# Finer-grained signalling between the routing matmuls, the one-hot masks and the first expert's gather

A Trainium2 kernel in raw Bass, reviewed for correctness before it was run.

## The reference

~~~python
import jax, jax.numpy as jnp
from jax import lax
import numpy as np
D_MODEL = 1024
BATCH = 1
SEQ = 256
DEPTH = 2
DEC_BATCH = 8
DEC_SEQ = 4
PAST_LEN = 256
PAGE_SIZE = 128
HEAD_DIM = 64
N_HEADS_A = D_MODEL // HEAD_DIM
MOBA_BLOCK = 256
MOBA_TOPK = 3
MOBA_QCHUNK = 128
DIL_GROUPS = ((128, 1), (512, 4), (2048, 16))
N_GROUPS_B = len(DIL_GROUPS)
N_HEADS_B = D_MODEL // (2 * HEAD_DIM)
W_MAX = max(w for w, _ in DIL_GROUPS)
ROT_DIM = HEAD_DIM // 4
ROPE_THETA = 500000.0
ATTN_SCALE = HEAD_DIM ** -0.5
D_FF = 2816
N_EXPERTS = 8
TOP_K = 2
D_FF_EXPERT = 3584
MOE_BLOCK = 128
N_A_LAYERS = DEPTH // 2
N_B_LAYERS = DEPTH - N_A_LAYERS
N_DENSE = (DEPTH + 1) // 2
N_MOE = DEPTH // 2
RMS_EPS = 1e-6
kernel_name = 'yoco_moba_dilated_moe_step'
def rmsnorm(x, g):
    xf = x.astype(jnp.float32)
    y = xf * lax.rsqrt(jnp.mean(xf * xf, axis=-1, keepdims=True) + RMS_EPS)
    return (y * g.astype(jnp.float32)).astype(x.dtype)
def rope(x, pos):
    half = ROT_DIM // 2
    inv = ROPE_THETA ** (-2.0 * jnp.arange(half, dtype=jnp.float32) / ROT_DIM)
    ang = pos.astype(jnp.float32)[:, None] * inv[None, :]
    shp = (pos.shape[0],) + (1,) * (x.ndim - 3) + (half,)
    cos = jnp.cos(ang).reshape(shp)
    sin = jnp.sin(ang).reshape(shp)
    xf = x.astype(jnp.float32)
    x1 = xf[..., :half]
    x2 = xf[..., half:ROT_DIM]
    return jnp.concatenate([x1 * cos - x2 * sin, x2 * cos + x1 * sin, xf[..., ROT_DIM:]], axis=-1).astype(x.dtype)
def swiglu(x, w_gu, w_down):
    g, u = jnp.split(x @ w_gu, 2, axis=-1)
    return (jax.nn.silu(g) * u) @ w_down
def moe_ffn(x, w_router, w_gu, w_down):
    n, d = x.shape
    logits = jnp.einsum('nd,de->ne', x, w_router, preferred_element_type=jnp.float32)
    top_val, top_idx = lax.top_k(logits, TOP_K)
    gates = jax.nn.softmax(top_val, axis=-1).astype(x.dtype)
    a = n * TOP_K
    e_flat = top_idx.reshape(-1)
    tok_flat = jnp.arange(a, dtype=jnp.int32) // TOP_K
    order = jnp.argsort(e_flat)
    e_sorted = e_flat[order]
    counts = jnp.bincount(e_flat, length=N_EXPERTS)
    starts = jnp.cumsum(counts) - counts
    padded = (counts + MOE_BLOCK - 1) // MOE_BLOCK * MOE_BLOCK
    pends = jnp.cumsum(padded)
    pstarts = pends - padded
    dest = pstarts[e_sorted] + (jnp.arange(a) - starts[e_sorted])
    n_blocks = -(-a // MOE_BLOCK) + N_EXPERTS
    slot_tok = jnp.full((n_blocks * MOE_BLOCK,), n, jnp.int32).at[dest].set(tok_flat[order])
    block_exp = jnp.clip(jnp.searchsorted(pends, jnp.arange(n_blocks) * MOE_BLOCK, side='right'), 0, N_EXPERTS - 1)
    x_pad = jnp.concatenate([x, jnp.zeros((1, d), x.dtype)], axis=0)
    def run_block(args):
        toks, e = args
        return swiglu(x_pad[toks], w_gu[e], w_down[e])
    out = lax.map(run_block, (slot_tok.reshape(n_blocks, MOE_BLOCK), block_exp)).reshape(-1, d)
    dest_orig = jnp.zeros_like(dest).at[order].set(dest)
    return jnp.sum(out[dest_orig].reshape(n, TOP_K, d) * gates[..., None], axis=1)
def a_qkv(x, pos, norm_g, w_qkv, qn, kn):
    n, t, _ = x.shape
    qkv = (rmsnorm(x, norm_g) @ w_qkv).reshape(n, t, 3, N_HEADS_A, HEAD_DIM)
    q = rope(rmsnorm(qkv[:, :, 0], qn), pos)
    k = rope(rmsnorm(qkv[:, :, 1], kn), pos)
    return q, k, qkv[:, :, 2]
def moba_one(q, k_seq, v_seq, q_start):
    qc, h, dh = q.shape
    nblk = k_seq.shape[0] // MOBA_BLOCK
    kb = k_seq.reshape(nblk, MOBA_BLOCK, h, dh)
    vb = v_seq.reshape(nblk, MOBA_BLOCK, h, dh)
    k_mean = jnp.mean(kb.astype(jnp.float32), axis=1)
    own = q_start // MOBA_BLOCK
    gate = jnp.einsum('qhd,nhd->qhn', q.astype(jnp.float32), k_mean)
    gate = jnp.where((jnp.arange(nblk) < own)[None, None, :], gate, -jnp.inf)
    n_sel = min(MOBA_TOPK, nblk)
    _, sel = lax.top_k(gate, n_sel)
    sel_ok = sel < own
    hid = jnp.arange(h)[None, :, None]
    k_sel = kb.transpose(2, 0, 1, 3)[hid, sel]
    v_sel = vb.transpose(2, 0, 1, 3)[hid, sel]
    s_sel = jnp.einsum('qhd,qhjkd->qhjk', q, k_sel, preferred_element_type=jnp.float32) * ATTN_SCALE
    s_sel = jnp.where(sel_ok[..., None], s_sel, -jnp.inf).reshape(qc, h, n_sel * MOBA_BLOCK)
    k_own = lax.dynamic_slice_in_dim(k_seq, own * MOBA_BLOCK, MOBA_BLOCK, axis=0)
    v_own = lax.dynamic_slice_in_dim(v_seq, own * MOBA_BLOCK, MOBA_BLOCK, axis=0)
    s_own = jnp.einsum('qhd,khd->qhk', q, k_own, preferred_element_type=jnp.float32) * ATTN_SCALE
    kpos = own * MOBA_BLOCK + jnp.arange(MOBA_BLOCK)
    qpos = q_start + jnp.arange(qc)
    s_own = jnp.where((kpos[None, :] <= qpos[:, None])[:, None, :], s_own, -jnp.inf)
    p = jax.nn.softmax(jnp.concatenate([s_sel, s_own], axis=-1), axis=-1).astype(v_seq.dtype)
    n_k = n_sel * MOBA_BLOCK
    o = jnp.einsum('qhk,qhkd->qhd', p[..., :n_k], v_sel.reshape(qc, h, n_k, dh))
    return o + jnp.einsum('qhk,khd->qhd', p[..., n_k:], v_own)
def moba_prompt(q, k, v):
    b, s, h, dh = q.shape
    pad = (-s) % MOBA_BLOCK
    kp = jnp.pad(k, ((0, 0), (0, pad), (0, 0), (0, 0)))
    vp = jnp.pad(v, ((0, 0), (0, pad), (0, 0), (0, 0)))
    qc = min(MOBA_QCHUNK, s)
    nc = s // qc
    def one(i):
        bi = i // nc
        start = (i % nc) * qc
        q_c = lax.dynamic_slice_in_dim(q[bi], start, qc, axis=0)
        return moba_one(q_c, kp[bi], vp[bi], start)
    return lax.map(one, jnp.arange(b * nc)).reshape(b, s, h, dh)
def moba_sample(q, k_new, v_new, pool_k, pool_v, page_table):
    nb, ns, h, dh = q.shape
    past = page_table.shape[1] * pool_k.shape[1]
    pad = (-(past + ns)) % MOBA_BLOCK
    def one(args):
        q_b, kn, vn, pages = args
        kseq = jnp.concatenate([pool_k[pages].reshape(past, h, dh).astype(kn.dtype), kn, jnp.zeros((pad, h, dh), kn.dtype)], axis=0)
        vseq = jnp.concatenate([pool_v[pages].reshape(past, h, dh).astype(vn.dtype), vn, jnp.zeros((pad, h, dh), vn.dtype)], axis=0)
        return moba_one(q_b, kseq, vseq, past)
    return lax.map(one, (q, k_new, v_new, page_table))
def shared_kv(x, pos, norm_g, w_kv, kn):
    n, t, _ = x.shape
    kv = (rmsnorm(x, norm_g) @ w_kv).reshape(n, t, 2, N_HEADS_B, HEAD_DIM)
    return rope(rmsnorm(kv[:, :, 0], kn), pos), kv[:, :, 1]
def b_query(x, pos, norm_g, w_q, qn):
    n, t, _ = x.shape
    q = (rmsnorm(x, norm_g) @ w_q).reshape(n, t, N_GROUPS_B, N_HEADS_B, HEAD_DIM)
    return rope(rmsnorm(q, qn), pos)
def dilated_prompt(q, k, v, dilation, span):
    b, s, h, dh = q.shape
    l = s // dilation
    nb = -(-l // span)
    lp = nb * span
    def strided(x):
        return x.reshape(b, l, dilation, h, dh).transpose(0, 2, 1, 3, 4)
    qs = jnp.pad(strided(q), ((0, 0), (0, 0), (0, lp - l), (0, 0), (0, 0))).reshape(b, dilation, nb, span, h, dh)
    def band(x):
        xp = jnp.pad(strided(x), ((0, 0), (0, 0), (span, lp - l), (0, 0), (0, 0)))
        prev = xp[:, :, :lp].reshape(b, dilation, nb, span, h, dh)
        cur = xp[:, :, span:].reshape(b, dilation, nb, span, h, dh)
        return jnp.concatenate([prev, cur], axis=3)
    kb, vb = band(k), band(v)
    sc = jnp.einsum('bdnqhc,bdnkhc->bdnhqk', qs, kb, preferred_element_type=jnp.float32) * ATTN_SCALE
    qa = jnp.arange(span)[:, None]
    kbi = jnp.arange(2 * span)[None, :]
    dist = qa - kbi + span
    m_k = jnp.arange(nb)[:, None, None] * span + kbi[None] - span
    mask = ((dist >= 0) & (dist <= span))[None] & (m_k >= 0)
    sc = jnp.where(mask[None, None, :, None], sc, -jnp.inf)
    lse = jax.nn.logsumexp(sc, axis=-1)
    p = jnp.exp(sc - lse[..., None]).astype(v.dtype)
    o = jnp.einsum('bdnhqk,bdnkhc->bdnqhc', p, vb)
    o = o.reshape(b, dilation, lp, h, dh)[:, :, :l].transpose(0, 2, 1, 3, 4).reshape(b, s, h, dh)
    lse = lse.transpose(0, 1, 2, 4, 3).reshape(b, dilation, lp, h)[:, :, :l].transpose(0, 2, 1, 3).reshape(b, s, h)
    return o, lse
def dilated_sample(q, k_ctx, v_ctx, dilation, span):
    qn = q.shape[1]
    w_buf = k_ctx.shape[1] - qn
    idx = w_buf + jnp.arange(qn)[:, None] - jnp.arange(span + 1)[None, :] * dilation
    valid = idx >= 0
    idxc = jnp.maximum(idx, 0)
    ks = k_ctx[:, idxc]
    vs = v_ctx[:, idxc]
    sc = jnp.einsum('nqhc,nqjhc->nqhj', q, ks, preferred_element_type=jnp.float32) * ATTN_SCALE
    sc = jnp.where(valid[None, :, None, :], sc, -jnp.inf)
    lse = jax.nn.logsumexp(sc, axis=-1)
    p = jnp.exp(sc - lse[..., None]).astype(v_ctx.dtype)
    return jnp.einsum('nqhj,nqjhc->nqhc', p, vs), lse
def merge_groups(outs, lses):
    w = jax.nn.softmax(jnp.stack(lses, axis=0), axis=0)
    o = jnp.sum(w[..., None] * jnp.stack(outs, axis=0).astype(jnp.float32), axis=0)
    return o.astype(outs[0].dtype)
def setup_inputs(seed: int = 0) -> dict:
    key = jax.random.key(seed)
    ks = jax.random.split(key, 32)
    n_pages = PAST_LEN // PAGE_SIZE
    n_used = DEC_BATCH * n_pages
    n_phys = n_used + n_used // 4
    w_buf = min(W_MAX, PAST_LEN)
    def nrm(k, shape, scale=1.0):
        return jax.random.normal(k, shape, jnp.float32) * scale
    def gain(k, shape):
        return 1.0 + 0.1 * jax.random.normal(k, shape, jnp.float32)
    return {
        'x_prompt': nrm(ks[0], (BATCH, SEQ, D_MODEL)),
        'x_sample': nrm(ks[1], (DEC_BATCH, DEC_SEQ, D_MODEL)),
        'cache_a_k': nrm(ks[2], (N_A_LAYERS, n_phys, PAGE_SIZE, N_HEADS_A, HEAD_DIM)),
        'cache_a_v': nrm(ks[3], (N_A_LAYERS, n_phys, PAGE_SIZE, N_HEADS_A, HEAD_DIM)),
        'cache_b_k': nrm(ks[4], (DEC_BATCH, w_buf, N_HEADS_B, HEAD_DIM)),
        'cache_b_v': nrm(ks[5], (DEC_BATCH, w_buf, N_HEADS_B, HEAD_DIM)),
        'page_table': jax.random.permutation(ks[6], n_phys)[:n_used].reshape(DEC_BATCH, n_pages).astype(jnp.int32),
        'norm_attn_a': gain(ks[7], (N_A_LAYERS, D_MODEL)),
        'w_qkv_a': nrm(ks[8], (N_A_LAYERS, D_MODEL, 3 * N_HEADS_A * HEAD_DIM), D_MODEL ** -0.5),
        'qnorm_a': gain(ks[9], (N_A_LAYERS, HEAD_DIM)),
        'knorm_a': gain(ks[10], (N_A_LAYERS, HEAD_DIM)),
        'w_o_a': nrm(ks[11], (N_A_LAYERS, N_HEADS_A * HEAD_DIM, D_MODEL), (N_HEADS_A * HEAD_DIM) ** -0.5),
        'norm_kv_b': gain(ks[12], (D_MODEL,)),
        'w_kv_b': nrm(ks[13], (D_MODEL, 2 * N_HEADS_B * HEAD_DIM), D_MODEL ** -0.5),
        'knorm_b': gain(ks[14], (HEAD_DIM,)),
        'norm_attn_b': gain(ks[15], (N_B_LAYERS, D_MODEL)),
        'w_q_b': nrm(ks[16], (N_B_LAYERS, D_MODEL, N_GROUPS_B * N_HEADS_B * HEAD_DIM), D_MODEL ** -0.5),
        'qnorm_b': gain(ks[17], (N_B_LAYERS, HEAD_DIM)),
        'w_o_b': nrm(ks[18], (N_B_LAYERS, N_HEADS_B * HEAD_DIM, D_MODEL), (N_HEADS_B * HEAD_DIM) ** -0.5),
        'norm_ffn': gain(ks[19], (DEPTH, D_MODEL)),
        'w_gu_dense': nrm(ks[20], (N_DENSE, D_MODEL, 2 * D_FF), D_MODEL ** -0.5),
        'w_down_dense': nrm(ks[21], (N_DENSE, D_FF, D_MODEL), D_FF ** -0.5),
        'w_router': nrm(ks[22], (N_MOE, D_MODEL, N_EXPERTS), D_MODEL ** -0.5),
        'w_gu_moe': nrm(ks[23], (N_MOE, N_EXPERTS, D_MODEL, 2 * D_FF_EXPERT), D_MODEL ** -0.5),
        'w_down_moe': nrm(ks[24], (N_MOE, N_EXPERTS, D_FF_EXPERT, D_MODEL), D_FF_EXPERT ** -0.5),
    }
def reference(x_prompt, x_sample, cache_a_k, cache_a_v, cache_b_k, cache_b_v, page_table,
              norm_attn_a, w_qkv_a, qnorm_a, knorm_a, w_o_a,
              norm_kv_b, w_kv_b, knorm_b, norm_attn_b, w_q_b, qnorm_b, w_o_b,
              norm_ffn, w_gu_dense, w_down_dense, w_router, w_gu_moe, w_down_moe):
    b, s, d = x_prompt.shape
    nb, ns, _ = x_sample.shape
    past = page_table.shape[1] * cache_a_k.shape[2]
    pos_p = jnp.arange(s)
    pos_s = past + jnp.arange(ns)
    xp, xs = x_prompt, x_sample
    ak_p, av_p, ak_s, av_s = [], [], [], []
    for l in range(DEPTH):
        if l < N_A_LAYERS:
            qp, kp, vp = a_qkv(xp, pos_p, norm_attn_a[l], w_qkv_a[l], qnorm_a[l], knorm_a[l])
            qs, ks_, vs_ = a_qkv(xs, pos_s, norm_attn_a[l], w_qkv_a[l], qnorm_a[l], knorm_a[l])
            op = moba_prompt(qp, kp, vp)
            os_ = moba_sample(qs, ks_, vs_, cache_a_k[l], cache_a_v[l], page_table)
            xp = xp + op.reshape(b, s, -1) @ w_o_a[l]
            xs = xs + os_.reshape(nb, ns, -1) @ w_o_a[l]
            ak_p.append(kp)
            av_p.append(vp)
            ak_s.append(ks_)
            av_s.append(vs_)
        else:
            j = l - N_A_LAYERS
            qp = b_query(xp, pos_p, norm_attn_b[j], w_q_b[j], qnorm_b[j])
            qs = b_query(xs, pos_s, norm_attn_b[j], w_q_b[j], qnorm_b[j])
            outs_p, lses_p, outs_s, lses_s = [], [], [], []
            for g, (win, dil) in enumerate(DIL_GROUPS):
                o_g, l_g = dilated_prompt(qp[:, :, g], kb_p, vb_p, dil, win // dil)
                outs_p.append(o_g)
                lses_p.append(l_g)
                o_g, l_g = dilated_sample(qs[:, :, g], k_ctx, v_ctx, dil, win // dil)
                outs_s.append(o_g)
                lses_s.append(l_g)
            xp = xp + merge_groups(outs_p, lses_p).reshape(b, s, -1) @ w_o_b[j]
            xs = xs + merge_groups(outs_s, lses_s).reshape(nb, ns, -1) @ w_o_b[j]
        tok = jnp.concatenate([xp.reshape(-1, d), xs.reshape(-1, d)], axis=0)
        h = rmsnorm(tok, norm_ffn[l])
        if l % 2 == 0:
            f = swiglu(h, w_gu_dense[l // 2], w_down_dense[l // 2])
        else:
            f = moe_ffn(h, w_router[l // 2], w_gu_moe[l // 2], w_down_moe[l // 2])
        tok = tok + f
        xp = tok[:b * s].reshape(b, s, d)
        xs = tok[b * s:].reshape(nb, ns, d)
        if l == N_A_LAYERS - 1:
            kb_p, vb_p = shared_kv(xp, pos_p, norm_kv_b, w_kv_b, knorm_b)
            kb_s, vb_s = shared_kv(xs, pos_s, norm_kv_b, w_kv_b, knorm_b)
            k_ctx = jnp.concatenate([cache_b_k.astype(kb_s.dtype), kb_s], axis=1)
            v_ctx = jnp.concatenate([cache_b_v.astype(vb_s.dtype), vb_s], axis=1)
    keep = min(W_MAX, s)
    a_k_prompt = jnp.stack(ak_p, axis=0)
    a_v_prompt = jnp.stack(av_p, axis=0)
    a_k_sample = jnp.stack(ak_s, axis=0)
    a_v_sample = jnp.stack(av_s, axis=0)
    b_k_prompt = kb_p[:, s - keep:]
    b_v_prompt = vb_p[:, s - keep:]
    return (xp, xs, a_k_prompt, a_v_prompt, b_k_prompt, b_v_prompt, a_k_sample, a_v_sample, kb_s, vb_s)
_drawn_inputs = setup_inputs
def setup_inputs(seed=0):
    import zlib
    import numpy as np
    out = dict(_drawn_inputs(seed))
    spreads = {}
    factors = {}
    for name, (base, spread) in spreads.items():
        noise = np.random.default_rng([zlib.crc32(name.encode()), seed]).standard_normal(out[name].shape)
        drawn = base * np.exp(spread * noise) if base else spread * noise
        out[name] = __import__('jax').numpy.asarray(drawn.astype(out[name].dtype))
    for name, factor in factors.items():
        out[name] = (out[name] * factor).astype(out[name].dtype)
    return out
~~~

## The kernel before

This version passed the check below.

Parts that the change does not touch are left out, as marked.

~~~python
import concourse.bass as bass
from concourse import mybir
from contextlib import ExitStack
F32 = mybir.dt.float32
F32R = mybir.dt.float32r
I32 = mybir.dt.int32
ALU = mybir.AluOpType
ACT = mybir.ActivationFunctionType
AXX = mybir.AxisListType.X
AXXY = mybir.AxisListType.XY
P = 128
D = 1024
KD = D // P
SEQ = 256
NSEQ, QLEN = 8, 4
NSAMP = NSEQ * QLEN
T = SEQ + NSAMP
PAST = 256
PAGE = 128
NPHYS = 20
DH = 64
HA, HB, GB = 16, 8, 3
FF = 2816
KF = FF // P
NE = 8
FE = 3584
KE = FE // P
SCALE = DH ** -0.5
EPS = 1e-6
NEG = -1e30
TB = [(0, P), (P, P), (2 * P, NSAMP)]
PIECE = 2048
RAW = 6
RING = 12
SPL = 3
QKV_P, WO_P, GU_P, DN_P, KV_P, QB_P, WOB_P = 12, 4, 22, 16, 4, 6, 2
PRE = QKV_P + WO_P + GU_P + DN_P + KV_P + QB_P + WOB_P
CAP, NG = 96, 3
HALF_W = (512, 384)
EXP_GU = 32
DN_CHUNKS = [2] * 12 + [1] * 4
EXP_DN = len(DN_CHUNKS)
PER = EXP_GU + EXP_DN
EXP_SIZE = [2048] * 16 + [1536] * 16 + [1024 * c for c in DN_CHUNKS]
EXP_AT = [sum(EXP_SIZE[:q]) for q in range(PER + 1)]
OVER = 5
CONST = {}
_at = 0
for _name, _n in (("ident", P), ("headsum", 32), ("headspread", P), ("featsum", P), ("cos", T), ("sin", T), ("before", P),
                  ("ones", P), ("slots", P), ("expert", NE * 3), ("over", 2 * NE * 2), ("row0", 3 * NE), ("extra", NE), ("fold", NE),
                  ("g_attn_a", KD), ("g_ffn0", KD), ("g_kv", KD), ("g_attn_b", KD), ("g_ffn1", KD),
                  ("qn_a", 1), ("kn_a", 1), ("qn_b", 1), ("kn_b", 1), ("eps", 1)):
    CONST[_name] = (_at, _at + _n)
    _at += _n
NCONST = _at
MASK_A = 384 + 2 * NSAMP
REGION = 98176
MASK_B = GB * 384 + 2 * GB * T
NBLK = NE + OVER
P_, S_ = "p", "s"
PARTNER = [*range(8, 16), *range(0, 8), *range(16, 32)]
UNITS_A = [(P_, 0), (S_, 0), (P_, 1), (S_, 1), (P_, 2), (S_, 2), (P_, 3), (P_, 4), (P_, 5), (S_, 3), (P_, 6), (P_, 7)]
UNITS_B = [(P_, 0), (S_, 0), (P_, 1), (S_, 1), (P_, 2), (P_, 3)]
# ... lines 64 to 69 left out
def build_program(nc, io):
    ctx = ExitStack()
    with ctx:
        def sb(name, shape, dt=F32):
            return ctx.enter_context(nc.sbuf_tensor(name, shape, dt))
        named = {}
        def sem(name):
            if name not in named:
                named[name] = ctx.enter_context(nc.semaphore(name))
# ... lines 79 to 88 left out
        def at(name, off, shape, dt=F32):
# ... lines 90 to 93 left out
            return nc.alloc_sbuf_tensor_at(name, shape, dt, offset=base + off)
        def con(name, rows=P):
            a, b = CONST[name]
            return cst[0:rows, a:b]
# ... lines 98 to 136 left out
        KS, VS, RS = 4 * 4 * T, 4 * 1024, 4 * PIECE
        A = attention("a", HA, 1, MASK_A, dict(
# ... lines 139 to 141 left out
        B = attention("b", HB, GB, MASK_B, dict(
# ... lines 143 to 153 left out
        V_BANKS = (4, 6)
# ... lines 155 to 190 left out
        am = at("am", 78848, [P, NG, 512])
        pm = at("pm", 86016, [P, 3, P])
        xgs = at("xgs", 89088, [P, D])
        out_toks = at("out_toks", 73728, [P, D])
# ... lines 195 to 198 left out
        FIRST_BANKS = (5, 0)
        HN_BANK, X_BANK = (0, 1, 2, 3, 4, 6), (1, 2, 3, 4, 6, 7)
        sel = at("sel", 93696, [P, 12, 3 * NE])
        pslot = at("pslot", 94848, [P, 3, NE])
        gslot = at("gslot", 94944, [P, 3, NE])
        rowf = at("rowf", 93184, [P, 4, 3])
# ... lines 205 to 209 left out
        h_rows = nc.dram_tensor("h_rows", (NBLK + 1, CAP, D), F32, kind="Internal").ap()
        o_rows = nc.dram_tensor("o_rows", (NBLK + 1, CAP, D), F32, kind="Internal").ap()
# ... lines 212 to 216 left out
        T_E, T_H, T_N = 0, OVER + 1, 2 * OVER + 2
        pgt = sb("pgt", [1, 2 * NSEQ], I32)
        qs = sb("qs", [P, 2])
        psum = ctx.enter_context(nc.psum_tensor("psum", [P, 8, 512], F32))
# ... lines 221 to 223 left out
        W = []
# ... lines 225 to 266 left out
        NORMS = dict(norm_a=0, norm_f=1, norm_b=2, norm_b2=3)
        NORM_BANK = dict(norm_a=7, norm_f=3, norm_b=7)
        def norm_count(tag, k):
            return KD * NORMS[tag] + k + 1
        P_WO = QKV_P
        P_GU = P_WO + WO_P
        P_DN = P_GU + GU_P
        P_WOB = PRE - WOB_P
# ... lines 275 to 421 left out
        def _(eng):
# ... lines 423 to 427 left out
            def cosine(b, r):
                eng.wait_ge(sem(f"gained_{b['tag']}"), r + 1)
                nc.gpsimd.tensor_tensor(b["dest"][r], b["gained"][r % 4], con("cos"), ALU.mult).then_inc(sem(f"waved_{b['tag']}"), 1)
            def sine(b, r):
                eng.wait_ge(sem(f"shuffled_{b['tag']}"), r + 1)
                nc.gpsimd.tensor_tensor(sq[:, 5 + r % 3], sq[:, 5 + r % 3], con("sin"), ALU.mult).then_inc(sem(f"waved_{b['tag']}"), 1)
            def store_keys(b, out):
                k0 = 8 if b is A else 0
# ... lines 436 to 557 left out
        def _(eng):
# ... lines 559 to 561 left out
            def norm_sum(tag, k):
                if k < KD // 2:
                    eng.wait_ge(sem("norm_squared"), k + 1)
                else:
                    eng.wait_ge(sem("x_squared"), k - KD // 2 + 1)
                ins = nc.tensor.matmul(ps[7][:, 0:T], con("featsum"), sq[:, k], start=k == 0, stop=k == KD - 1)
                if k == KD - 1:
                    ins.then_inc(sem("norm_summed"), 1)
            def norm_total(tag, added):
                eng.wait_ge(sem("norm_added"), added)
                nc.tensor.matmul(ps[NORM_BANK[tag]][:, 0:T], con("featsum"), sq[:, 0], start=True, stop=True).then_inc(sem("norm_summed"), 1)
            def first_tile():
                eng.wait_ge(hi_ready, 1)
# ... lines 575 to 583 left out
            def project(b, tiles, sources):
                nrot, nt = b["nrot"], b["nrot"] + b["nv"]
                fresh = set()
                for m in range(nt + 2):
# ... lines 588 to 612 left out
                    if m % 4 == 0 and 1 <= m // 4 <= nrot // 4:
# ... lines 614 to 617 left out
                        for c in range(4):
                            ins = nc.tensor.matmul(ps[4][32 * c:32 * c + 32, 0:T], con("headsum"), sq[:, (4 * g + c) % 5], start=True, stop=True)
                        ins.then_inc(sem(f"head_summed_{b['tag']}"), 1)
                    if m % 2 == 1 and 0 <= m - 7 < nrot:
# ... lines 622 to 631 left out
            def turn_values(b, v):
# ... lines 633 to 638 left out
                for t0, n in TB:
                    ins = nc.tensor.transpose(ps[V_BANKS[v % 2]][0:n, t0:t0 + P], b["vT"][:, v, t0:t0 + n], con("ident"))
                ins.then_inc(sem(f"vtok_turned_{tg}"), 1)
            def attend(b):
# ... lines 643 to 681 left out
                def turn_probs(k, kind):
# ... lines 683 to 696 left out
                    for c in range(2):
                        nc.tensor.transpose(bank[:, c * P:(c + 1) * P], p[:, c * P:(c + 1) * P], con("ident"))
                    w = P if kind == P_ else NSAMP
                    nc.tensor.transpose(bank[0:w, 2 * P:3 * P], p[:, 2 * P:2 * P + w], con("ident")).then_inc(sem(f"pt_turned_{tg}"), 1)
                def pair_values(ks, j):
                    eng.wait_ge(sem(f"pt_copied_{tg}"), ks[1] + 1)
# ... lines 703 to 715 left out
                def sample_values(k, z):
# ... lines 717 to 725 left out
                    for s in range(4):
# ... lines 727 to 733 left out
                        ins.then_inc(sem(f"spv_done_{tg}"), 1)
                pick = con("ident").rearrange("p (j s h q) -> p s h j q", j=4, s=4, h=2)
                def pick_rows(z):
                    eng.wait_ge(sem("so_scaled"), b["z0"] + z + 1)
# ... lines 738 to 807 left out
            for k in range(KD):
                eng.wait_ge(sem("norm_lo_ready"), norm_count("norm_f", k))
                for t in range(4):
                    slot, c = (P_GU + t // 2) % SPL, (k * 2 + t % 2) * P
                    ins = three(ps[4 + t][:, 0:T], whi[:, slot, c:c + P], wlo[:, slot, c:c + P], hh[:, k], hl[:, k], k == 0, k == KD - 1)
                    if k == KD - 1:
                        ins.then_inc(tile_sem(tiles_gu, t), 1)
            norm_total("norm_f", KD - 1)
            for i in range(1, GU_P // 2):
                for part in range(2):
                    pc = P_GU + 2 * i + part
                    take(pc)
                    if i >= 2 and part == 0:
                        eng.wait_ge(sem("gated"), 2 * (i - 1))
                    if i == 1 and part == 1:
                        eng.wait_ge(sem("norm_root"), NORMS["norm_f"] + 1)
                    for s in range(2):
                        bank = ps[4 * ((i + 1) % 2) + 2 * part + s]
                        for k in range(KD):
                            c = (k * 2 + s) * P
                            ins = three(bank[:, 0:T], whi[:, pc % SPL, c:c + P], wlo[:, pc % SPL, c:c + P], hh[:, k], hl[:, k],
                                        k == 0, k == KD - 1)
                        ins.then_inc(tile_sem(tiles_gu, 4 * i + 2 * part + s), 1)
            for m in range(KD):
                for part in range(2):
                    pc = P_DN + 2 * m + part
                    take(pc)
                    if m < 4 and part == 0:
                        if m == 0:
                            eng.wait_ge(sem("gated"), KF - 2)
                    elif part == 0:
                        eng.wait_ge(sem("added_dn"), m - 3)
                    for k in range(11):
                        kk = 11 * part + k
                        if m == 0:
                            eng.wait_ge(sem("act_lo"), kk + 1)
                        ins = three(ps[m % 4][:, 0:T], whi[:, pc % SPL, k * P:(k + 1) * P], wlo[:, pc % SPL, k * P:(k + 1) * P],
                                    gh[:, kk], gl[:, kk], kk == 0, kk == KF - 1)
                    ins.then_inc(pieces_used, 1)
            project(B, tiles_b, lambda m: ("norm_b2", hh2, hl2) if 4 <= m < 16 else ("norm_b", hh, hl))
            attend(B)
            residual(P_WOB, tiles_wob, "wob", B)
            def turn_rows(src, bank, i):
                half, c = i % 2, i // 2
                t0, w = TB[c]
                for u in range(4):
                    ins = nc.tensor.transpose(ps[bank][0:w, u * P:(u + 1) * P], src[:, 4 * half + u, t0:t0 + w], con("ident"))
                return ins
            def turn_gained(i):
                if i == 0:
                    eng.wait_ge(sem("x_gained"), KD)
                turn_rows(hn, HN_BANK[i], i).then_inc(sem("gained_turned"), 1)
            def turn_raw(i):
                eng.wait_ge(sem("rows_ready"), (2, 3, 4, 5, 6, 6)[i])
                if i == 5:
                    eng.wait_ge(sem("route_ready"), 1)
                turn_rows(xT, X_BANK[i], i).then_inc(sem("x_turned"), 1)
            router(1)
            turn_gained(0)
            turn_gained(1)
            eng.wait_ge(sem("logits_copied"), 1)
            for c, (t0, w) in enumerate(TB):
                ins = nc.tensor.matmul(ps[7][0:w, 8 * c:8 * c + 8], lg[:, t0:t0 + w], con("fold"), start=True, stop=True)
            ins.then_inc(sem("logits_turned"), 1)
            eng.wait_ge(sem("row_added"), KD - 1)
            for c, (t0, w) in enumerate(TB):
                ins = nc.tensor.matmul(ps[5][0:w, c:c + 1], sq[:, 0, t0:t0 + w], con("ones")[:, 0:1], start=True, stop=True)
            ins.then_inc(sem("rows_summed"), 1)
            for i in range(2, 6):
                turn_gained(i)
            eng.wait_ge(sem("chosen"), 1)
            for c, (t0, w) in enumerate(TB):
                for d in range(c + 1):
                    wd = TB[d][1]
                    tri = con("before" if d == c else "ones", wd)[:, 0:w]
                    ins = nc.tensor.matmul(ps[7][0:w, 32 + 8 * c:40 + 8 * c], tri, sel[0:wd, 0, 8 * d:8 * d + 8], start=d == 0, stop=d == c)
            for d in range(3):
                wd = TB[d][1]
                ins = nc.tensor.matmul(ps[7][:, 56:64], con("ones", wd), sel[0:wd, 0, 8 * d:8 * d + 8], start=d == 0, stop=d == 2)
            ins.then_inc(sem("placed"), 1)
            turn_raw(0)
            turn_raw(1)
            def scatter():
                eng.wait_ge(sem("pmt_copied"), NG)
                eng.wait_ge(sem("last_copied"), 2)
                for c, (t0, w) in enumerate(TB):
                    if c == 2:
                        eng.wait_ge(sem("y_added"), 2)
                    for r in range(NG):
                        for j in range(4):
                            row = slice(32 * j, 32 * j + 32)
                            ins = nc.tensor.matmul(ps[j + 4 * (c % 2)][0:w, 0:256], pmt4[row, r, t0:t0 + w],
                                                   out_rows[row, r, :], start=r == 0, stop=r == NG - 1)
                    ins.then_inc(sem("scattered"), 1)
            def one_hot_turn(r):
                if r == 0:
                    eng.wait_ge(sem("one_hot"), 2)
                if r == 2:
                    eng.wait_ge(sem("pmt_copied"), 1)
                for c, (t0, w) in enumerate(TB):
                    ins = nc.tensor.transpose(ps[(6, 7, 6)[r]][:, t0:t0 + w], pm4[0:w, c, r, :], con("ident", w)[:, 0:w])
                ins.then_inc(sem("one_hot_turned"), 1)
            def gather():
                eng.wait_ge(sem("one_hot"), 1)
                for c, (t0, w) in enumerate(TB):
                    eng.wait_ge(sem("rows_ready"), 2 * c + 2)
                    for r in range(NG):
                        for j in range(4):
                            ins = nc.tensor.matmul(ps[FIRST_BANKS[r // 2]][32 * j:32 * j + 32, 256 * (r % 2):256 * (r % 2) + 256],
                                                   pm[0:w, c, 32 * r:32 * r + 32], htok[0:w, c, 256 * j:256 * j + 256],
                                                   start=c == 0 and r != 1, stop=c == 2, skip_group_check=r < 2)
                ins.then_inc(sem("rows_gathered"), 1)
            def take_expert(n, q):
                before = PRE // RAW if q % RING < RAW else 0
                eng.wait_ge(exp_loaded[q % RING], 16 * (PER // RING) * n + 16 * (before + q // RING + 1))
            def gate_or_up(n, q):
                half, part, k = q // 16, q // 8 % 2, q % 8
                wd = HALF_W[half]
                take_expert(n, q)
                for r in range(NG):
                    for j in range(4):
                        ins = nc.tensor.matmul(ps[NG * part + r][32 * j:32 * j + 32, 0:wd], xg[:, r, 32 * k:32 * k + 32],
                                               wexp[:, q % RING, wd * j:wd * j + wd], start=k == 0, stop=k == KD - 1)
                ins.then_inc(pieces_used, 1)
            def expert_begin(n):
                eng.wait_ge(sem("xg_ready"), n + 1)
                for q in range(8):
                    gate_or_up(n, q)
            def expert(n, last=False):
                for q in range(8, EXP_GU):
                    if q == 8:
                        eng.wait_ge(sem("x_rows"), 6)
                    if q == 16:
                        eng.wait_ge(sem("silu_done"), 6 * n + NG)
                    if q == 24:
                        eng.wait_ge(sem("gated_up"), 6 * n + NG)
                    gate_or_up(n, q)
                    if last and q == 8:
                        eng.wait_ge(sem("out_copied"), n + 1)
                        one_hot_turn(0)
                        one_hot_turn(1)
                    if last and q == 11:
                        one_hot_turn(2)
                kk = 0
                for dq in range(EXP_DN):
                    q = EXP_GU + dq
                    take_expert(n, q)
                    if dq == 0:
                        eng.wait_ge(sem("act_ready"), 6 * n + NG)
                        eng.wait_ge(sem("out_copied"), n + 1)
                        if last:
                            eng.wait_ge(sem("pmt_copied"), NG)
                    for k in range(DN_CHUNKS[dq]):
                        if kk == 16:
                            eng.wait_ge(sem("act_ready"), 6 * n + 2 * NG)
                        for r in range(NG):
                            for j in range(4):
                                ins = nc.tensor.matmul(ps[6 + r // 2][32 * j:32 * j + 32, 256 * (r % 2):256 * (r % 2) + 256], act[:, r, 32 * kk:32 * kk + 32],
                                                       wexp[:, q % RING, k * D + 256 * j:k * D + 256 * j + 256],
                                                       start=kk == 0 and r != 1, stop=kk == KE - 1, skip_group_check=r < 2)
                        kk += 1
                    ins.then_inc(pieces_used, 1)
            gather()
            for i in range(2, 6):
                turn_raw(i)
            eng.wait_ge(sem("x_rows"), 2)
            expert_begin(0)
            for n in range(NE - 1):
                expert(n)
                expert_begin(n + 1)
            eng.wait_ge(sem("route_ready"), 3)
            over = eng.value_load(tab[0:1, T_N:T_N + 1], min_val=0, max_val=OVER)
            with eng.If(over == 0):
                expert(NE - 1, last=True)
                scatter()
            with eng.Else():
                with eng.Fori(0, OVER) as t:
                    expert(t + NE - 1)
                    expert_begin(t + NE)
                expert(OVER + NE - 1, last=True)
                scatter()
        @block.scalar
        def _(eng):
            eng.wait_ge(sem("gains_loaded"), 16)
            done = [0]
            def split_upto(p):
                while done[0] <= min(p, PRE - 1):
                    src = W[done[0]]
                    split_hi(eng, done[0], src.shape[1] * src.shape[2])
                    done[0] += 1
            eps = con("eps")
            def square(tag, k, add_tag=None):
                if add_tag:
# ... lines 1001 to 1188 left out
            nc.scalar.activation(mst[:, 0:2, 1], ps[5][:, 0:2], ACT.Sqrt, bias=eps, scale=1.0 / D)
            nc.scalar.activation(mst[0:NSAMP, 2, 1:2], ps[5][0:NSAMP, 2:3], ACT.Sqrt, bias=con("eps", NSAMP), scale=1.0 / D).then_inc(sem("column_ready"), 1)
            eng.wait_ge(sem("row_factor"), 1)
            for i in range(6):
# ... lines 1193 to 1251 left out
        def _(eng):
# ... lines 1253 to 1264 left out
            V = nc.vector
# ... lines 1266 to 1453 left out
                        if t >= 4:
                            eng.wait_ge(sem("gated"), t - 3)
                        V.tensor_tensor(gate_s[:, t % 4], ps[4 * ((i + 1) % 2) + s][:, 0:T], rs[:, 0], ALU.mult).then_inc(sem("gate_normed"), 1)
                    split_upto(P_GU + 2 * i + 3)
                    for s in range(2):
                        t = 2 * i + s
                        eng.wait_ge(tile_sem(tiles_gu, 4 * i + 2 + s), tile_count(tiles_gu, 4 * i + 2 + s))
                        if t >= 4:
                            eng.wait_ge(sem("act_lo"), t - 3)
                        V.tensor_tensor(gate_u[:, t % 4], ps[4 * ((i + 1) % 2) + 2 + s][:, 0:T], rs[:, 0], ALU.mult).then_inc(sem("up_normed"), 1)
                        eng.wait_ge(sem("silued"), t + 1)
                        eng.wait_ge(sem("up_normed"), t + 1)
                        V.tensor_tensor(gate_u[:, t % 4], gate_s[:, t % 4], gate_u[:, t % 4], ALU.mult).then_inc(sem("gated"), 1)
                if i >= 1:
                    for s in range(2):
                        t = 2 * (i - 1) + s
                        eng.wait_ge(sem("act_hi"), t + 1)
                        V.tensor_tensor(gl[:, t], gate_u[:, t % 4], gh[:, t].bitcast(F32), ALU.subtract).then_inc(sem("act_lo"), 1)
            for m in range(KD):
                split_upto(P_DN + 2 * m + 3)
                eng.wait_ge(pieces_used, P_DN + 2 * m + 2)
                add_tile(m, "dn")
                norm_gain("norm_b", "g_kv", m)
                norm_lo("norm_b", m, hh, hl)
            eng.wait_ge(sem("norm_lo_ready"), norm_count("norm_b", KD - 1))
            for k in range(KD):
                norm_gain("norm_b2", "g_attn_b", k)
            for k in range(KD):
                norm_lo("norm_b2", k, hh2, hl2)
            project(B, tiles_b)
            attend(B)
            split_upto(PRE - 1)
            eng.wait_ge(sem("router_loaded"), 16)
            g1 = CONST["g_ffn1"][0]
            chain(V.memset(rwg[:, :, :], 0.0))
            V.tensor_tensor(rwg[:, :, 0:NE], rw[:, :, :], cst[:, g1:g1 + KD].unsqueeze(2).to_broadcast([P, KD, NE]), ALU.mult).then_inc(sem("router_scaled"), 1)
            V.memset(pslot[:, :, :], 0.0)
            V.memset(ovf[:, 1, :], 1.0)
            V.memset(tabf[:, :], NE - 1.0)
            V.memset(sel[:, :, :], 0.0)
            chain(V.memset(mst[:, :, :], 1.0))
            V.memset(mst[:, :, 0], 0.0).then_inc(sem("mst_ready"), 1)
            for m in range(KD):
                eng.wait_ge(tile_sem(tiles_wob, m), tile_count(tiles_wob, m))
                add_tile(m, "wob")
                V.tensor_scalar(hn[:, m], xT[:, m], cst[:, g1 + m:g1 + m + 1], None, ALU.mult).then_inc(sem("x_gained"), 1)
            def s3(i, rows=P):
                return sel[0:rows, i, :].rearrange("p (c e) -> p c e", e=NE)
            def bc(col):
                return mst[:, :, col:col + 1].to_broadcast([P, 3, NE])
            iota = con("expert").rearrange("p (c e) -> p c e", e=NE)
            def first_max(src, top, onehot):
                chain(V.tensor_reduce(mst[:, :, top], s3(src), AXX, ALU.max))
                chain(V.tensor_tensor(s3(2), s3(src), bc(top), ALU.is_ge))
                chain(V.scalar_tensor_tensor(out=s3(3), in0=s3(2), scalar=-64.0, in1=iota, op0=ALU.mult, op1=ALU.add))
                chain(V.tensor_reduce(mst[:, :, 7], s3(3), AXX, ALU.min))
                chain(V.tensor_tensor(s3(onehot), s3(3), bc(7), ALU.is_equal))
            eng.wait_ge(sem("logits_turned"), 1)
            V.tensor_copy(sel[:, 1, 0:16], ps[7][:, 0:16])
            chain(V.tensor_copy(sel[0:NSAMP, 1, 16:24], ps[7][0:NSAMP, 16:24]))
            first_max(1, 5, 4)
            eng.wait_ge(sem("column_ready"), 1)
            V.reciprocal(mst[:, :, 2], mst[:, :, 1]).then_inc(sem("row_factor"), 1)
            chain(V.scalar_tensor_tensor(out=s3(7), in0=s3(4), scalar=-3.0e38, in1=s3(1), op0=ALU.mult, op1=ALU.add))
            first_max(7, 6, 5)
            V.tensor_tensor(sel[:, 0, 0:16], sel[:, 4, 0:16], sel[:, 5, 0:16], ALU.add)
            V.tensor_tensor(sel[0:NSAMP, 0, 16:24], sel[0:NSAMP, 4, 16:24], sel[0:NSAMP, 5, 16:24], ALU.add).then_inc(sem("chosen"), 1)
            eng.wait_ge(sem("row_factor"), 1)
            eng.wait_ge(sem("chosen"), 1)
            eng.wait_ge(sem("placed"), 1)
            for c, (t0, w) in enumerate(TB):
                ins = V.scalar_tensor_tensor(out=pslot[0:w, c, 0:NE], in0=ps[7][0:w, 32 + 8 * c:40 + 8 * c], scalar=1.0,
                                             in1=sel[0:w, 0, 8 * c:8 * c + 8], op0=ALU.add, op1=ALU.mult)
            chain(ins)
            def one_hot(e):
                for c, (t0, w) in enumerate(TB):
                    ins = V.tensor_scalar(pm[0:w, c, :], con("slots", w), pslot[0:w, c, e:e + 1], None, ALU.is_equal)
                ins.then_inc(sem("one_hot"), 1)
            def one_hot_last():
                for c, (t0, w) in enumerate(TB):
                    for r in range(NG):
                        ins = V.tensor_scalar(pm4[0:w, c, r, :].rearrange("p (j s) -> p j s", j=4),
                                              con("slots", w)[:, 32 * r:32 * r + 32].unsqueeze(1).to_broadcast([w, 4, 32]),
                                              pslot[0:w, c, NE - 1:NE], None, ALU.is_equal)
                ins.then_inc(sem("one_hot"), 1)
            def add_mixed(j, c):
                w = TB[c][1]
                ins = V.scalar_tensor_tensor(out=xtok[0:w, c, :], in0=mixed[j][0:w, c, :], scalar=mst[0:w, c, 6 + j:7 + j], in1=xtok[0:w, c, :],
                                             op0=ALU.mult, op1=ALU.add)
                if c == 2:
                    chain(ins)
            def add_rows(i):
                c, half = i // 2, i % 2
                w = TB[c][1]
                if i == 0:
                    eng.wait_ge(sem("route_ready"), 4)
                eng.wait_ge(sem("scattered"), c + 1)
                y = xtok[0:w, c, 512 * half:512 * half + 512].rearrange("p (j d) -> p j d", j=2)
                src = psum[0:w, 4 * (c % 2) + 2 * half:4 * (c % 2) + 2 * half + 2, 0:256]
                V.scalar_tensor_tensor(out=y, in0=src, scalar=gslot[0:w, c, NE - 1:NE], in1=y, op0=ALU.mult, op1=ALU.add)\
                    .then_inc(sem("y_added"), 1)
            one_hot(0)
            chain(V.tensor_tensor(mst[:, :, 3], mst[:, :, 6], mst[:, :, 5], ALU.subtract))
            V.tensor_tensor(mst[:, :, 3], mst[:, :, 3], mst[:, :, 2], ALU.mult).then_inc(sem("mst_ready"), 1)
            ov = lambda i: ovf[:, i, :]
            ovb = CONST["over"][0]
            ov_e, ov_b = cst[:, ovb:ovb + 16], cst[:, ovb + 16:ovb + 32]
            cnt = ps[7][:, 56:64].unsqueeze(2).to_broadcast([P, NE, 2])
            V.tensor_tensor(ov(0).rearrange("p (e b) -> p e b", b=2), cnt, ov_b.rearrange("p (e b) -> p e b", b=2), ALU.is_gt).then_inc(sem("route_ready"), 1)
            eng.wait_ge(sem("rows_gathered"), 1)
            V.transpose(xg[:, 0:2, :].rearrange("p r n -> p (r n)"), ps[FIRST_BANKS[0]][:, 0:512])
            V.transpose(xg[:, 2, :], ps[FIRST_BANKS[1]][:, 0:256]).then_inc(sem("xg_ready"), 1)
            def fours(lo):
                return ovw[:, lo:lo + 16 * OVER].rearrange("p (j x) -> p j x", j=OVER)
            four = lambda a: a.unsqueeze(1).to_broadcast([P, OVER, 16])
            j0 = CONST["slots"][0]
            eng.wait_ge(sem("route_ready"), 1)
            chain(V.tensor_tensor_scan(ov(2), ov(1), ov(0), 0.0, ALU.mult, ALU.add))
            starts = ov(2).rearrange("p (e b) -> p e b", b=2)[:, :, 0]
            V.scalar_tensor_tensor(out=ovf[:, 3, 0:NE], in0=starts, scalar=float(CAP), in1=con("extra"), op0=ALU.mult, op1=ALU.add)
            V.tensor_tensor(s3(10), pslot[:, :, :], con("row0").rearrange("p (c e) -> p c e", e=NE), ALU.add)
            chain(V.tensor_scalar(s3(8), pslot[:, :, :], CAP + 0.5, None, ALU.is_gt))
            chain(V.tensor_tensor(s3(8), s3(8), ovf[:, 3, 0:NE].unsqueeze(1).to_broadcast([P, 3, NE]), ALU.mult))
            chain(V.tensor_tensor(s3(10), s3(10), s3(8), ALU.add))
            V.tensor_tensor(s3(8), s3(4), s3(10), ALU.mult)
            chain(V.tensor_tensor(s3(9), s3(5), s3(10), ALU.mult))
            V.tensor_reduce(rowf[:, 0, :], s3(8), AXX, ALU.add)
            chain(V.tensor_reduce(rowf[:, 1, :], s3(9), AXX, ALU.add))
            chain(V.tensor_scalar(rowf[:, 2:4, :], rowf[:, 0:2, :], float(CAP), None, ALU.add))
            V.tensor_copy(rowi.rearrange("p k c -> p (k c)"), rowf.rearrange("p k c -> p (k c)")).then_inc(sem("route_ready"), 1)
            chain(V.tensor_reduce(tabf[:, T_N:T_N + 1], ov(0), AXX, ALU.max))
            V.tensor_scalar(tabf[:, T_N:T_N + 1], tabf[:, T_N:T_N + 1], float(OVER), None, ALU.mult)
            chain(V.tensor_tensor(fours(0), four(ov(2)), cst[:, j0:j0 + OVER].unsqueeze(2).to_broadcast([P, OVER, 16]), ALU.is_equal))
            chain(V.tensor_tensor(fours(0), fours(0), four(ov(0)), ALU.mult))
            chain(V.tensor_reduce(ovf[:, 4, 0:OVER], fours(0), AXX, ALU.add))
            chain(V.tensor_tensor(fours(80), fours(0), four(ov_e), ALU.mult))
            chain(V.tensor_reduce(ovf[:, 5, 0:OVER], fours(80), AXX, ALU.add))
            V.tensor_scalar(tabf[:, T_E:T_E + OVER], ovf[:, 5, 0:OVER], NE - 1.0, None, ALU.add)
            V.memset(tabf[:, T_H + OVER:T_H + OVER + 1], NBLK - 1.0)
            chain(V.scalar_tensor_tensor(out=ovf[:, 6, 0:OVER], in0=cst[:, j0:j0 + OVER], scalar=-(OVER + 1.0), in1=ovf[:, 4, 0:OVER],
                                         op0=ALU.add, op1=ALU.mult))
            chain(V.tensor_scalar(tabf[:, T_H:T_H + OVER], ovf[:, 6, 0:OVER], NBLK - 1.0, None, ALU.add))
            V.tensor_copy(tab[:, :], tabf[:, :]).then_inc(sem("route_ready"), 1)
            eng.wait_ge(sem("column_ready"), 2)
            chain(V.tensor_scalar(mst[:, :, 5], mst[:, :, 4], 1.0, None, ALU.add))
            chain(V.reciprocal(mst[:, :, 6], mst[:, :, 5]))
            chain(V.tensor_tensor(mst[:, :, 7], mst[:, :, 6], mst[:, :, 4], ALU.mult))
            V.tensor_tensor(s3(2), s3(4), bc(6), ALU.mult)
            chain(V.tensor_tensor(s3(3), s3(5), bc(7), ALU.mult))
            V.tensor_tensor(gslot[:, :, :], s3(2), s3(3), ALU.add).then_inc(sem("route_ready"), 1)
            def expert(n, first=False, last=False):
                def turn(half, r):
                    wd, k0 = HALF_W[half], 16 * half
                    eng.wait_ge(sem("gated_up"), 6 * n + NG * half + r + 1)
                    V.transpose(act[:, r, 32 * k0:32 * k0 + wd], am[:, r, 0:wd]).then_inc(sem("act_ready"), 1)
                def gate_up(half, r):
                    wd = HALF_W[half]
                    eng.wait_ge(sem("silu_done"), 6 * n + NG * half + r + 1)
                    eng.wait_ge(pieces_used, PER * n + PRE + 16 * half + 16)
                    if half == 1 or not first:
                        eng.wait_ge(sem("act_ready"), 6 * n + NG * half)
                    V.tensor_tensor(am[:, r, 0:wd], sg[:, r, 0:wd], ps[NG + r][:, 0:wd], ALU.mult).then_inc(sem("gated_up"), 1)
                if last:
                    one_hot_last()
                for half in range(2):
                    if half == 1 and last:
                        eng.wait_ge(sem("rows_moved"), 192)
                        eng.wait_ge(sem("x_rows"), 6)
                        eng.wait_ge(sem("route_ready"), 4)
                        for i in range(6):
                            add_mixed(i // 3, i % 3)
                    for r in range(NG):
                        gate_up(half, r)
                    for r in range(NG):
                        turn(half, r)
                if not last:
                    eng.wait_ge(pieces_used, PER * n + PRE + EXP_GU)
                    eng.wait_ge(sem("xg_loaded"), 16 * n + 16)
                    for r in range(NG):
                        for j in range(4):
                            ins = V.transpose(xg[32 * j:32 * j + 32, r, :], xgs[32 * r:32 * r + 32, 256 * j:256 * j + 256])
                    ins.then_inc(sem("xg_ready"), 1)
            for n in range(NE - 1):
                expert(n, first=n == 0)
# ... lines 1638 to 1651 left out
def constants():
# ... lines 1653 to 1666 left out
    pos = np.concatenate([np.arange(SEQ), np.tile(PAST + np.arange(QLEN), NSEQ)]).astype(np.float32)
# ... lines 1668 to 1675 left out
    put("ones", 1.0)
    put("slots", (i[None, :] + 1.0) * np.ones((P, 1)))
    put("fold", i[:, None] % 32 == np.arange(NE)[None, :])
    put("expert", np.tile(np.arange(NE), 3)[None, :] * np.ones((P, 1)))
    over = np.concatenate([np.repeat(np.arange(NE), 2) - (NE - 1.0), np.tile([1.0 * CAP, 2.0 * CAP], NE)])
    put("over", over[None, :] * np.ones((P, 1)))
    block = np.where(np.arange(NE) < NE - 1, np.arange(NE), NBLK - 1)
    put("row0", np.tile(1.0 * CAP * block - 1.0, 3)[None, :] * np.ones((P, 1)))
# ... lines 1684 to 1722 left out
def kernel(x_prompt, x_sample, cache_a_k, cache_a_v, cache_b_k, cache_b_v, page_table,
# ... lines 1724 to 1736 left out
    for name, v in (("qn_a", qnorm_a), ("kn_a", knorm_a), ("qn_b", qnorm_b), ("kn_b", knorm_b)):
        lo, hi = CONST[name]
        const[:, lo] = np.tile(np.asarray(v).reshape(DH), 2)
# ... lines 1740 to 1748 left out
    io = {k[3:]: nc.dram_tensor(k, v.shape, mybir.dt.from_np(v.dtype), kind="ExternalInput").ap() for k, v in arrays.items()}
    for name, shape in (("y", (T, D)), ("ak", (HA * DH, T)), ("av", (T, HA * DH)), ("bk", (HB * DH, T)), ("bv", (T, HB * DH))):
        io[name] = nc.dram_tensor(f"out_{name}", shape, F32, kind="ExternalOutput").ap()
# ... lines 1752 to 1761 left out
~~~

## The change

The change shortens the serial routing stretch before the first expert. The tensor engine signals `placed` once after the slot prefix sums and again after the per-expert counts, so the vector engine can compute `pslot` and the one-hot masks without waiting for the counts. Each of the three one-hot chunks signals separately, so `gather()` can begin on token chunk 0 while chunks 1 and 2 are still being built. The later waits on `one_hot` are renumbered to match, and a wait for `placed` = 2 is added before `cnt`.

~~~diff
--- before.py
+++ after.py
@@ -880,8 +880,9 @@
                 for d in range(c + 1):
                     wd = TB[d][1]
                     tri = con("before" if d == c else "ones", wd)[:, 0:w]
                     ins = nc.tensor.matmul(ps[7][0:w, 32 + 8 * c:40 + 8 * c], tri, sel[0:wd, 0, 8 * d:8 * d + 8], start=d == 0, stop=d == c)
+            ins.then_inc(sem("placed"), 1)
             for d in range(3):
                 wd = TB[d][1]
                 ins = nc.tensor.matmul(ps[7][:, 56:64], con("ones", wd), sel[0:wd, 0, 8 * d:8 * d + 8], start=d == 0, stop=d == 2)
             ins.then_inc(sem("placed"), 1)
@@ -900,17 +901,17 @@
                                                    out_rows[row, r, :], start=r == 0, stop=r == NG - 1)
                     ins.then_inc(sem("scattered"), 1)
             def one_hot_turn(r):
                 if r == 0:
-                    eng.wait_ge(sem("one_hot"), 2)
+                    eng.wait_ge(sem("one_hot"), 4)
                 if r == 2:
                     eng.wait_ge(sem("pmt_copied"), 1)
                 for c, (t0, w) in enumerate(TB):
                     ins = nc.tensor.transpose(ps[(6, 7, 6)[r]][:, t0:t0 + w], pm4[0:w, c, r, :], con("ident", w)[:, 0:w])
                 ins.then_inc(sem("one_hot_turned"), 1)
             def gather():
-                eng.wait_ge(sem("one_hot"), 1)
                 for c, (t0, w) in enumerate(TB):
+                    eng.wait_ge(sem("one_hot"), c + 1)
                     eng.wait_ge(sem("rows_ready"), 2 * c + 2)
                     for r in range(NG):
                         for j in range(4):
                             ins = nc.tensor.matmul(ps[FIRST_BANKS[r // 2]][32 * j:32 * j + 32, 256 * (r % 2):256 * (r % 2) + 256],
@@ -1526,10 +1527,9 @@
                                              in1=sel[0:w, 0, 8 * c:8 * c + 8], op0=ALU.add, op1=ALU.mult)
             chain(ins)
             def one_hot(e):
                 for c, (t0, w) in enumerate(TB):
-                    ins = V.tensor_scalar(pm[0:w, c, :], con("slots", w), pslot[0:w, c, e:e + 1], None, ALU.is_equal)
-                ins.then_inc(sem("one_hot"), 1)
+                    V.tensor_scalar(pm[0:w, c, :], con("slots", w), pslot[0:w, c, e:e + 1], None, ALU.is_equal).then_inc(sem("one_hot"), 1)
             def one_hot_last():
                 for c, (t0, w) in enumerate(TB):
                     for r in range(NG):
                         ins = V.tensor_scalar(pm4[0:w, c, r, :].rearrange("p (j s) -> p j s", j=4),
@@ -1557,8 +1557,9 @@
             V.tensor_tensor(mst[:, :, 3], mst[:, :, 3], mst[:, :, 2], ALU.mult).then_inc(sem("mst_ready"), 1)
             ov = lambda i: ovf[:, i, :]
             ovb = CONST["over"][0]
             ov_e, ov_b = cst[:, ovb:ovb + 16], cst[:, ovb + 16:ovb + 32]
+            eng.wait_ge(sem("placed"), 2)
             cnt = ps[7][:, 56:64].unsqueeze(2).to_broadcast([P, NE, 2])
             V.tensor_tensor(ov(0).rearrange("p (e b) -> p e b", b=2), cnt, ov_b.rearrange("p (e b) -> p e b", b=2), ALU.is_gt).then_inc(sem("route_ready"), 1)
             eng.wait_ge(sem("rows_gathered"), 1)
             V.transpose(xg[:, 0:2, :].rearrange("p r n -> p (r n)"), ps[FIRST_BANKS[0]][:, 0:512])
~~~

## The check

The check is the build for the chip, then a run in the instruction-level simulator with its race detector on. The run must end, and the outputs must be finite and agree with the reference within bounds. The ways it can end:

A. it passes
B. a data race: two accesses to the same memory (SBUF, PSUM or DRAM) that nothing orders, a PSUM bank conflict among them
C. a semaphore race: a wait that different increments can meet, or an increment or clear that is not ordered with a wait and can change what the wait sees
D. deadlock or hang: instructions wait on each other for ever, whether the build finds the cycle, the simulator stops, or the run times out
E. NaN or inf turns up in an output or on the way
F. wrong values: finite, but they differ from the reference by more than the check allows
G. a read of memory that was never written or still holds another tile's data, or an access out of bounds
H. the build refuses the kernel: no space, an operand or instruction that the hardware rules do not allow, or a check of the builder such as low-precision accumulation
I. the chip stops the program with an error

## The review, before the run

**`placed` counts.** There are two increments, both on tensor-engine matmuls that complete in program order. The first sits on the c=2, d=2 prefix matmul and the second on the d=2 count matmul. The vector engine waits for 1 before `pslot`, and the new `eng.wait_ge(sem("placed"), 2)` stands before `cnt` is used. Neither wait can be met by the wrong increment, and the values are right.

**Bank 7 between the two increments.** The prefix sums go to `ps[7][0:w, 32 + 8 * c:40 + 8 * c]`, columns 32–55. The counts go to `ps[7][:, 56:64]`. The columns are disjoint, but the bank is the same.

- The count matmuls write all 128 partitions, so they touch all four quadrants.
- After `placed` = 1, the tensor engine continues directly into three count matmuls, with no wait between.
- On the same event the vector engine issues three `scalar_tensor_tensor` reads of bank 7. Chunks 0 and 1 read 128 partitions and chunk 2 reads 32.
- The other waits before those reads, `row_factor` and `chosen`, concern earlier work. The count matmuls are ordered only by `placed` = 2, which the vector engine waits for after `one_hot(0)` and two `mst` operations.

So a PSUM read and tensor-engine writes in one bank and the same quadrants are unordered. The Trainium skill's PSUM page says such a pair collides even at disjoint columns, and that guarding must be by bank × quadrant. The old single increment came after the counts and closed this window.

The surrounding code mostly keeps banks apart. The row sums use bank 5 while the logits sit in bank 7. `HN_BANK` avoids 5 and 7. `turn_raw(5)` waits for `route_ready` before it writes bank 7. This is the place that deserves the least trust. A detector that compares only bytes would let it through; one that checks banks would stop here.

**Accumulation bits.** The first count matmul has `start=True` and clears the written bits of bank 7. It does not clear data, and every prefix group is already closed. The earlier version had the same sequence. Safe.

**`one_hot` counts.** `one_hot(0)` now gives 3 and `one_hot_last()` gives 1, total 4. `one_hot_turn(0)` waits for 4. In the overflow branch only the expert with `last=True` adds the fourth, and the looped experts add none. Safe.

**`gather()` on `pm`.** Chunk c is read after `one_hot` ≥ c + 1. All increments come from the vector engine in order, and each chunk is separate bytes of `pm`. Safe.

**`gather()` on banks 5 and 0.** The scalar engine's read of `ps[5]` precedes `column_ready`, which the vector engine waits for before any one-hot. `rows_ready` ≥ 2 covers the copy out of bank 0. The first `one_hot` increment carries the same history that matters here. `rows_gathered` still follows all three chunks, so the `xg` transposes stay ordered.

**`sel` row 0.** The count matmuls still read it while the vector engine runs ahead. The later visible vector writes go to other rows of `sel`, so there is no write-after-read fault.

**`cnt` and `turn_raw(5)`.** `cnt` is read after `placed` = 2, and `route_ready` = 1 fires on that read. The transposes into bank 7 therefore remain behind it.

**Deadlock.** The count matmuls need only `chosen`, already signalled. The three one-hot increments of `one_hot(0)`, which `gather()` waits for, do not depend on `gather()`. No cycle.

**Shapes, initialisation, numerics.** Operands and shapes are unchanged. `placed` = 1 guarantees that columns 32–55 are written. If no collision disturbed the data, the arithmetic would be identical.

Chances: A 0.21, B 0.68, C 0.03, D 0.02, E 0.01, F 0.02, G 0.01, H 0.01, I 0.01.

Forecast: B

## The result

The version failed with a data race.

~~~text
PsumBankConflict: PSUM bank conflict (core 0): DVE READ(psum) and the earlier PE WRITE(psum) both use PSUM bank 7, partitions 0-31, and nothing orders them: the earlier instruction is PE instruction #3726 and engine DVE is only synchronized with PE instructions through #3724. Two engines may not access one 2048-byte PSUM bank within the same 32-partition quadrant at the same time, reads included and whether or not their bytes overlap (here partitions 0-127 on PE and 0-127 on DVE): the bank is one single-ported RAM per partition and the hardware does not arbitrate. On trn2 the NEFF runs to completion and NRT reports TRAINIUM_NC_ERROR_TYPE_PSUM_COLLISION (NRT_EXEC_COMPLETED_WITH_ERR, code 1004), a colliding read can return corrupted data and a colliding Activation or DVE write is mostly dropped; measured for every pairing of a PE write, an Activation read or write and a DVE read or write in one block, clean across quadrants and across banks. Order the two with a semaphore wait, or put them on different banks. (neuron-cc's scheduler fences such pairs, in a pass concourse does not run; Tile serializes the accesses to each PSUM bank.)
Prior Instruction I-7299 :  PE Matmult out=[dt.float32@psum_set+3640:[[4096, 128], [1, 8]]] in=[dt.float32@sel_122_set+8:[[288, 128], [1, 8]], dt.float32@cst_set+1120:[[1517, 128], [1, 128]]] start_tensor_calc=False stop_tensor_calc=False tile_size=(128, 128) tile_position=(0, 0) 
Current Instruction I-17773 : DVE TensorScalarPtr wait:S[placed]>=1 out=[dt.float32@pslot_123_set:[[24, 128], [1, 8]]] in=[dt.float32@psum_set+3616:[[4096, 128], [1, 8]], 1, dt.float32@sel_122_set:[[288, 128], [1, 8]]] op0=AluOpType.add reverse0=False op1=AluOpType.mult reverse1=False apply_transpose=False is_tensor_scalar_addr=False is_scalar_tensor_tensor=True is_tensor_tensor_scan=False negate_second_output=False 
~~~

## The repair

A later version passed the same check. Against the failing version:

~~~diff
--- before.py
+++ after.py
@@ -853,19 +853,19 @@
                 for u in range(4):
                     ins = nc.tensor.transpose(ps[bank][0:w, u * P:(u + 1) * P], src[:, 4 * half + u, t0:t0 + w], con("ident"))
                 return ins
             def turn_gained(i):
                 if i == 0:
                     eng.wait_ge(sem("x_gained"), KD)
                 turn_rows(hn, HN_BANK[i], i).then_inc(sem("gained_turned"), 1)
             def turn_raw(i):
                 eng.wait_ge(sem("rows_ready"), (2, 3, 4, 5, 6, 6)[i])
-                if i == 5:
+                if i == 2:
                     eng.wait_ge(sem("route_ready"), 1)
                 turn_rows(xT, X_BANK[i], i).then_inc(sem("x_turned"), 1)
             router(1)
             turn_gained(0)
             turn_gained(1)
             eng.wait_ge(sem("logits_copied"), 1)
             for c, (t0, w) in enumerate(TB):
                 ins = nc.tensor.matmul(ps[7][0:w, 8 * c:8 * c + 8], lg[:, t0:t0 + w], con("fold"), start=True, stop=True)
             ins.then_inc(sem("logits_turned"), 1)
@@ -876,24 +876,25 @@
             for i in range(2, 6):
                 turn_gained(i)
             eng.wait_ge(sem("chosen"), 1)
             for c, (t0, w) in enumerate(TB):
                 for d in range(c + 1):
                     wd = TB[d][1]
                     tri = con("before" if d == c else "ones", wd)[:, 0:w]
                     ins = nc.tensor.matmul(ps[7][0:w, 32 + 8 * c:40 + 8 * c], tri, sel[0:wd, 0, 8 * d:8 * d + 8], start=d == 0, stop=d == c)
             ins.then_inc(sem("placed"), 1)
+            turn_raw(0)
+            turn_raw(1)
+            eng.wait_ge(sem("rows_ready"), 4)
             for d in range(3):
                 wd = TB[d][1]
-                ins = nc.tensor.matmul(ps[7][:, 56:64], con("ones", wd), sel[0:wd, 0, 8 * d:8 * d + 8], start=d == 0, stop=d == 2)
+                ins = nc.tensor.matmul(ps[3][:, 0:8], con("ones", wd), sel[0:wd, 0, 8 * d:8 * d + 8], start=d == 0, stop=d == 2)
             ins.then_inc(sem("placed"), 1)
-            turn_raw(0)
-            turn_raw(1)
             def scatter():
                 eng.wait_ge(sem("pmt_copied"), NG)
                 eng.wait_ge(sem("last_copied"), 2)
                 for c, (t0, w) in enumerate(TB):
                     if c == 2:
                         eng.wait_ge(sem("y_added"), 2)
                     for r in range(NG):
                         for j in range(4):
                             row = slice(32 * j, 32 * j + 32)
@@ -1553,19 +1554,19 @@
                 V.scalar_tensor_tensor(out=y, in0=src, scalar=gslot[0:w, c, NE - 1:NE], in1=y, op0=ALU.mult, op1=ALU.add)\
                     .then_inc(sem("y_added"), 1)
             one_hot(0)
             chain(V.tensor_tensor(mst[:, :, 3], mst[:, :, 6], mst[:, :, 5], ALU.subtract))
             V.tensor_tensor(mst[:, :, 3], mst[:, :, 3], mst[:, :, 2], ALU.mult).then_inc(sem("mst_ready"), 1)
             ov = lambda i: ovf[:, i, :]
             ovb = CONST["over"][0]
             ov_e, ov_b = cst[:, ovb:ovb + 16], cst[:, ovb + 16:ovb + 32]
             eng.wait_ge(sem("placed"), 2)
-            cnt = ps[7][:, 56:64].unsqueeze(2).to_broadcast([P, NE, 2])
+            cnt = ps[3][:, 0:8].unsqueeze(2).to_broadcast([P, NE, 2])
             V.tensor_tensor(ov(0).rearrange("p (e b) -> p e b", b=2), cnt, ov_b.rearrange("p (e b) -> p e b", b=2), ALU.is_gt).then_inc(sem("route_ready"), 1)
             eng.wait_ge(sem("rows_gathered"), 1)
             V.transpose(xg[:, 0:2, :].rearrange("p r n -> p (r n)"), ps[FIRST_BANKS[0]][:, 0:512])
             V.transpose(xg[:, 2, :], ps[FIRST_BANKS[1]][:, 0:256]).then_inc(sem("xg_ready"), 1)
             def fours(lo):
                 return ovw[:, lo:lo + 16 * OVER].rearrange("p (j x) -> p j x", j=OVER)
             four = lambda a: a.unsqueeze(1).to_broadcast([P, OVER, 16])
             j0 = CONST["slots"][0]
             eng.wait_ge(sem("route_ready"), 1)
~~~

## Which parts matter

Each of these was run through the same check:

- only the part of the repair at lines 862 to 862 (from `if i == 5:`) of the failing version: failed with a data race, as before
- only the part of the repair at lines 885 to 890 (from `for d in range(3):`) of the failing version: passed the check
- only the part of the repair at lines 1562 to 1562 (from `cnt = ps[7][:, 56:64].unsqueeze(2).to_broadcast([P, NE, 2])`) of the failing version: failed with a data race, as before

## Why

The fault is the early `ins.then_inc(sem("placed"), 1)` after the prefix sums, together with the count matmuls still writing the bank those sums sit in. The prefix sums go to `ps[7][0:w, 32 + 8 * c:40 + 8 * c]` and the counts to `ps[7][:, 56:64]`. The columns are disjoint, but the bank is the same and the counts cover every quadrant.

In order of events, the tensor engine finishes the c=2, d=2 prefix matmul and raises `placed` to 1. With no wait between, it goes on to the three count matmuls. The vector engine passes `eng.wait_ge(sem("placed"), 1)` and reads bank 7 for `pslot`. Nothing orders that read against the counts, because `placed` = 2 is awaited only before `cnt`.

The message matches by arithmetic.
- The matmul writes at 3640 = 7·512 + 56 and reads `sel` at offset 8 = 8·d. It is therefore the d=1 count matmul, which agrees with both its start and stop flags being False.
- The vector instruction reads at 3616 = 7·512 + 32 and writes `pslot` at its start, so it is the c=0 `scalar_tensor_tensor`.
- DVE is synchronized through PE #3724 and the writer is #3726. That fits #3724 being the signalling prefix matmul, with the d=0 and d=1 counts after it.

Before the change the only increment followed the counts, so the read came after all six prefix and three count matmuls.

In the repair, the part at lines 885 to 890 alone passed. By reading, the line in it that matters sends the counts to `ps[3][:, 0:8]`, so after `placed` = 1 the tensor engine no longer writes bank 7 during the reads. The next bank 7 writer shown is `turn_raw(5)`, which comes after a `route_ready` wait. The added `eng.wait_ge(sem("rows_ready"), 4)` guards bank 3: `HN_BANK[3]` is 3, and `turn_raw(2)` uses the same count before writing that bank. Moving `turn_raw(0)` and `turn_raw(1)` ahead gives the tensor engine work on banks 1 and 2 first and has no part in the reported pair. These pieces were not run separately.

That part alone clears the check but is not a right program. `cnt` would still read `ps[7][:, 56:64]`, where the counts no longer go. Those columns most likely hold earlier data: `norm_total`, for example, writes `ps[7][:, 0:T]` when called with `norm_b`, though that call is among the parts left out. `cnt` only feeds comparisons with 96 and 192, so the outputs can agree by luck of the inputs. What the stale values were is not shown.

The line `cnt = ps[3][:, 0:8]` makes the overflow test read the real counts. Alone it left the race, because the counts still went to bank 7.

Moving `if i == 5:` to `if i == 2:` also left the race when applied alone. Once `cnt` reads bank 3 it is needed by reading: `turn_raw(2)` writes bank 3, and `gather()` waits only on `one_hot` and `rows_ready`, not on the `cnt` read. The wait still covers `turn_raw(5)`, which comes later on the same engine. The repair without this line was not run.

All three parts together cure the fault, and that version passed. Whether other pairs, such as the c=1 read or the d=2 count, would also have been reported is not shown, since the tool stopped at the first.

## On a chip

Yes, it can do harm if the two accesses overlap in time: the Trainium skill's PSUM page says a tensor-engine write and a vector read in one bank and quadrant raise `PSUM_COLLISION` even at disjoint columns, and the tool message adds that a colliding read can return corrupted data. Corrupted prefix sums could put wrong slots into `pslot`, so tokens could be dropped or sent to the wrong slots. Whether these short instructions would actually overlap on a chip was not run.

## The review in hindsight

The review was right, in both the letter and the place. The step that decided it was to keep asking about the bank after the columns had proved disjoint: "The columns are disjoint, but the bank is the same", followed by "the tensor engine continues directly into three count matmuls, with no wait between". It then checked that `row_factor` and `chosen` concern earlier work and that `placed` = 2 is awaited too late to help the `pslot` reads.

The tool named one of the pairs the review described, the d=1 count matmul and the c=0 read. The review left open whether the detector compares bytes or banks, and the message settles that it compares banks per 32-partition quadrant. No step of the review is contradicted by the result.

## What to carry to other kernels

When a semaphore increment is moved earlier, list every instruction the producer still issues after it and check each one's PSUM bank and quadrants against what the released consumer touches. Disjoint columns in one bank do not make a matmul write and a vector read safe. When a result moves to another bank, check at least three things that must move with it: the reader's address, the wait that frees the new bank, and the wait that keeps the bank's next writer off until the read is done. A passing check does not prove all three moved: here one part passed while the reader still pointed at the old bank.
